# A change to a kernel

A Trainium2 kernel in raw Bass. Each change is traced through the code before it is run; then its result is given, and at the end why.

## The inputs

From the reference program:

~~~python
D_MODEL = 1024
BATCH = 1
SEQ = 256
DEPTH = 4
N_MIXERS = 3
N_FOX_LAYERS = (DEPTH + 2) // 3
N_HGRN_LAYERS = (DEPTH + 1) // 3
N_CONV_LAYERS = DEPTH // 3
FOX_HEADS = 16
FOX_HEAD_DIM = D_MODEL // FOX_HEADS
FOX_BLOCK = 128
FOX_IN_WIDTH = 3 * D_MODEL + FOX_HEADS
FORGET_BIAS_INIT = 1.0
HGRN_EXPAND = 128
HGRN_HEADS = D_MODEL // HGRN_EXPAND
HGRN_KEY_DIM = HGRN_EXPAND
HGRN_VAL_DIM = D_MODEL // HGRN_HEADS
HGRN_KEY_WIDTH = HGRN_HEADS * HGRN_KEY_DIM
HGRN_VAL_WIDTH = HGRN_HEADS * HGRN_VAL_DIM
HGRN_IN_WIDTH = 2 * HGRN_KEY_WIDTH + 2 * HGRN_VAL_WIDTH
HGRN_CHUNK = 64
CONV_WIDTH = 3
N_GROUPS = 4
EXPERTS_PER_GROUP = 8
N_EXPERTS = N_GROUPS * EXPERTS_PER_GROUP
TOP_K = 2
EXPERT_DIM = 256
DEEPNORM_ALPHA = (2 * DEPTH) ** 0.25
DEEPNORM_BETA = (8 * DEPTH) ** -0.25
LN_EPS = 1e-5
RMS_EPS = 1e-6
kernel_name = 'hybrid_fox_hgrn2_shortconv_hmoe_deepnorm'
_drawn_inputs = setup_inputs
def setup_inputs(seed: int = 0) -> dict:
    key = jax.random.key(seed)
    ks = jax.random.split(key, 22)
    d = D_MODEL
    return {
        'x': _normal(ks[0], (BATCH, SEQ, d), 1.0),
        'ln_mix_g': 1.0 + _normal(ks[1], (DEPTH, d), 0.02),
        'ln_mix_b': _normal(ks[2], (DEPTH, d), 0.02),
        'ln_ffn_g': 1.0 + _normal(ks[3], (DEPTH, d), 0.02),
        'ln_ffn_b': _normal(ks[4], (DEPTH, d), 0.02),
        'fox_w_in': _normal(ks[5], (N_FOX_LAYERS, d, FOX_IN_WIDTH), d ** -0.5),
        'fox_b_f': FORGET_BIAS_INIT + _normal(ks[6], (N_FOX_LAYERS, FOX_HEADS), 0.1),
        'fox_w_out': _normal(ks[7], (N_FOX_LAYERS, d, d), d ** -0.5 * DEEPNORM_BETA),
        'hgrn_w_in': _normal(ks[8], (N_HGRN_LAYERS, d, HGRN_IN_WIDTH), d ** -0.5),
        'hgrn_lb_logits': _normal(ks[9], (DEPTH, HGRN_KEY_WIDTH), 0.1),
        'hgrn_norm_g': 1.0 + _normal(ks[10], (N_HGRN_LAYERS, HGRN_VAL_DIM), 0.02),
        'hgrn_w_out': _normal(ks[11], (N_HGRN_LAYERS, HGRN_VAL_WIDTH, d), HGRN_VAL_WIDTH ** -0.5 * DEEPNORM_BETA),
        'conv_w_in': _normal(ks[12], (N_CONV_LAYERS, d, 3 * d), d ** -0.5),
        'conv_w': _normal(ks[13], (N_CONV_LAYERS, CONV_WIDTH, d), CONV_WIDTH ** -0.5),
        'conv_w_out': _normal(ks[14], (N_CONV_LAYERS, d, d), d ** -0.5 * DEEPNORM_BETA),
        'moe_w_group': _normal(ks[15], (DEPTH, d, N_GROUPS), d ** -0.5),
        'moe_b_group': _normal(ks[16], (DEPTH, N_GROUPS), 0.01),
        'moe_w_expert': _normal(ks[17], (DEPTH, d, N_EXPERTS), d ** -0.5),
        'moe_b_expert': _normal(ks[18], (DEPTH, N_EXPERTS), 0.01),
        'moe_w_gate': _normal(ks[19], (DEPTH, N_EXPERTS, d, EXPERT_DIM), d ** -0.5),
        'moe_w_up': _normal(ks[20], (DEPTH, N_EXPERTS, d, EXPERT_DIM), d ** -0.5),
        'moe_w_down': _normal(ks[21], (DEPTH, N_EXPERTS, EXPERT_DIM, d), EXPERT_DIM ** -0.5 * DEEPNORM_BETA),
    }
def setup_inputs(seed=0):
    import zlib
    import numpy as np
    out = dict(_drawn_inputs(seed))
    spreads = {}
    factors = {'fox_b_f': 3.877,
     'hgrn_lb_logits': 6.402,
     'hgrn_norm_g': 7.12,
     'moe_b_group': 8.0,
     'moe_b_expert': 8.0}
    for name, (base, spread) in spreads.items():
        noise = np.random.default_rng([zlib.crc32(name.encode()), seed]).standard_normal(out[name].shape)
        drawn = base * np.exp(spread * noise) if base else spread * noise
        out[name] = __import__('jax').numpy.asarray(drawn.astype(out[name].dtype))
    for name, factor in factors.items():
        out[name] = (out[name] * factor).astype(out[name].dtype)
    return out
~~~

## The kernel

This version passes the check below. Parts that the changes do not touch are left out, as marked.

~~~python
import math
from contextlib import ExitStack
import numpy as np
import concourse.bass as bass
from concourse import mybir
F32 = mybir.dt.float32
I32 = mybir.dt.int32
ACT = mybir.ActivationFunctionType
ALU = mybir.AluOpType
AX = mybir.AxisListType.X
P = 128
D = 1024
KD = D // P
T = 256
TC = T // P
DEPTH = 4
HEADS, HD = 16, 64
HH, HK = 8, 128
CW = 3
NG, EG = 4, 8
NE = NG * EG
ED = 256
FC = ED // P
HB = 512
NH = D // HB
# ... lines 26 to 28 left out
QE = 4
W = P // QE
NQ = NE // QE
NW = T // W
GU = 4
# ... lines 34 to 37 left out
SLOTS = RING + EARLY
# ... lines 39 to 50 left out
def slot_plan():
    at, nth, held = {}, {}, [0] * SLOTS
    order = list(range(RING))
    e0, e1, e2, e3, e4 = range(RING, SLOTS)
    def put(unit, slot):
        held[slot] += 1
        at[unit], nth[unit] = slot, held[slot]
# ... lines 58 to 61 left out
        cycle = {0: r[2:] + [e3, e4, e0, e2, e1] + r[:2],
                 1: r[4:] + r[:2] + [e0, e1, e2, e3, e4] + r[2:4],
                 2: [e1, e2, e3, e4] + r[2:] + [r[0], e0, r[1]]}[KINDS[l]]
        for v in range(NQ * QU):
            put(("moe", l, v), cycle[v % SLOTS])
        order = [s for s in (cycle * 2)[NQ * QU % SLOTS:][:SLOTS] if s < RING]
# ... lines 68 to 76 stand in the diff
        "tri": i <= j, "ones": np.ones((P, P)), "strict": i < j,
        "alpha": np.eye(P) * ALPHA,
        "causal": np.concatenate([(j > i) * BIG, np.zeros((P, P)), (j > i) * BIG], 1),
        "iota": np.broadcast_to(np.arange(W) + 1, (P, W)),
        "eps": np.full((P, 1), LN_EPS),
        "rev": np.broadcast_to(EG - np.arange(EG), (P, EG)),
    }
    spans, masks = [], []
    for m in LEVELS:
        block_i, block_j = i // (2 * m), j // (2 * m)
        mid = block_j * 2 * m + m
        later = (j >= mid) & (i >= mid) & (i <= j)
        earlier = (j < mid) & (i > j) & (i < mid)
        spans.append(later | earlier)
        masks.append((block_i == block_j) & (i < mid) & (j >= mid))
    parts["ident"] = np.eye(P)
    at, n = {}, 0
# ... lines 94 to 100 stand in the diff
O_AT = 10240
TABLES_AT = EARLY_AT + (EARLY - 1) * UNIT
AHEAD = 3
SOON = 6
class Fills:
    def __init__(self):
        self.no, self.bank, self.drains = {}, {}, {}
        self.of = {"A": 0, "V": 0}
        self.user, self.before = {}, {}
    def add(self, key, bank, drainers):
        self.no[key] = len(self.no) + 1
        self.bank[key], self.drains[key] = bank, []
        for d in drainers:
            self.of[d] += 1
            self.drains[key].append((d, self.of[d]))
        self.before[key] = self.user.get(bank)
        self.user[bank] = key
    def mark(self, name, banks):
        self.before[name] = [self.user[b] for b in banks if b in self.user]
# ... lines 120 to 123 left out
def plan():
    f = Fills()
    turn = [0]
    def rot(n, base=0):
        turn[0] += 1
        return base + turn[0] % n
    def transposed_x(j):
        for c, half in X_ORDER(j):
            f.add(("xT", j, c, half), rot(4), X_DRAINS(j, c, half))
    transposed_x(-1)
    for l in range(DEPTH):
        kind = KINDS[l]
        if kind == 0:
# ... lines 137 to 159 left out
            for c in range(TC):
                f.add(("oT", l, c, 1), rot(4), "AV"[c])
        elif kind == 1:
            for h in range(NH):
                for c in range(TC):
                    f.add(("fg", l, h, c), rot(8), "A")
            for h in range(NH):
                f.add(("lb", l, h), rot(8), "A")
            for m in range(4):
                f.add(("q", l, m), rot(8), "A")
            for c in range(TC):
                for half in range(2):
                    f.add(("kT", l, c, half), rot(8), "A")
            for name in "ig":
                for h in range(NH):
# ... lines 175 to 198 stand in the diff
            for c in range(TC):
                f.add(("oT", l, c, 1), 2 + c, "AV"[c])
        else:
            for name, drainer in (("b", "A"), ("c", "A"), ("h", "V")):
                for m in range(4):
                    f.add((name, l, m), rot(8), drainer)
        f.mark(("z banks", l), range(4, 8))
        transposed_x(2 * l)
        f.add(("logits", l), rot(4), "V")
        f.add(("rank", l), rot(4), "V")
# ... lines 209 to 212 left out
FILLS = plan()
def build(nc, a, out):
    with ExitStack() as ctx:
        def sb(name, shape, dt=F32):
            return ctx.enter_context(nc.sbuf_tensor(name, shape, dt))
        def sem(name):
            return ctx.enter_context(nc.semaphore(name))
# ... lines 220 to 225 left out
        extra = work[:, O_AT + TC * D:]
# ... lines 227 to 231 left out
        psum = ctx.enter_context(nc.psum_tensor("psum", [P, 8, HB], F32))
        def table(name):
            return const[:, CONST_AT[name][0]:CONST_AT[name][1]]
        ident, ones, tri, strict = (table(n) for n in ("ident", "ones", "tri", "strict"))
        ln_eps = table("eps")
        alpha_i, causal, iota, rev = (table(n) for n in ("alpha", "causal", "iota", "rev"))
        def region(t, at, shape):
            n = int(np.prod(shape))
            v = t[:, at:at + n]
            if len(shape) == 1:
                return v
            names = "abcd"[:len(shape)]
            spec = f"p ({' '.join(names)}) -> p {' '.join(names)}"
            return v.rearrange(spec, **{k: s for k, s in zip(names[:-1], shape[:-1])})
# ... lines 246 to 255 left out
        sm = region(extra, 0, [3, 384])
        pT = region(extra, 1152, [2, 384])
        psums = region(extra, 1920, [HEADS, TC])
        nmax = region(extra, 1952, [3, TC])
        rsum = region(extra, 1958, [2, TC])
        oT = region(work, 0, [KD, T])
        affine = region(work, EARLY_AT, [2, D])
        qT = region(work, 0, [HH, T])
        kT = region(work, 2048, [HH, T])
        fg = region(work, 4096, [TC, D])
        i_sb = region(work, 6144, [TC, D])
        sg_sb = region(work, 8192, [TC, D])
# ... lines 268 to 278 stand in the diff
        rms = region(small, 368, [TC, HH])
        bT = region(work, 0, [KD, T])
        PADT = T + CW - 1
        zT = region(work, 2048, [KD, PADT])
        yT = region(work, 2048 + KD * PADT, [KD, T])
# ... lines 284 to 318 left out
        gates = region(work, 4160, [TC, NE])
# ... lines 320 to 324 left out
        const_in, b_in, w_r_in, wf_in, taps_in, lb_in, cum_in, norm_in = (
            sem(n) for n in ("const_in", "b_in", "w_r_in", "wf_in", "taps_in", "lb_in", "cum_in", "norm_in"))
        x_in = [sem(f"x_in{c}") for c in range(TC)]
        affine_in, last_in, tables_in, spans_in = (sem(n) for n in ("affine_in", "last_in", "tables_in", "spans_in"))
        unit_in = [sem(f"unit_in{s}") for s in range(SLOTS)]
        part_in, half_in = [sem(f"part_in{s}") for s in range(1, PARTS)], sem("half_in")
        unit_used, half_ready = sem("unit_used"), sem("half_ready")
        bank_filled = sem("bank_filled")
        drained_by = {"A": sem("drained_act"), "V": sem("drained_dve")}
        x_ready, z_ready = [sem(f"x_ready{c}") for c in range(TC)], sem("z_ready")
        nmr_ready, last_ready = sem("nmr_ready"), sem("last_ready")
        var_ready, seed_ready = sem("var_ready"), sem("seed_ready")
        ones_set = sem("ones_set")
        dve_step, act_step = sem("dve_step"), sem("act_step")
        lfz_ready, lfe_ready, lf_ready = sem("lfz_ready"), sem("lfe_ready"), sem("lf_ready")
# ... lines 340 to 349 stand in the diff
        MOE = ("sel_ready", "gathered", "xw_ready", "silu_ready", "h_ready", "hT_filled", "hT_ready",
               "y0_ready", "y1_ready", "sel_made")
        first = {n: sem(f"{n}_1") for n in MOE}
        more = {n: sem(f"{n}_n") for n in MOE + ("combined", "shifted")}
        first["unit_used"], more["unit_used"] = unit_used, sem("unit_used_n")
        more_in = [sem(f"more_in{s}") for s in range(RING)]
        out_written = sem("out_written")
        def spare(sems):
            return FREE if sems is more else 0
        def filled(key):
            return bank_filled, FILLS.no[key]
        def drained(key, part=-1):
            engine, count = FILLS.drains[key][part]
            return drained_by[engine], count
        def nmr_count(j, c):
            return 3 * (j // 2) + (c + 1 if j % 2 == 0 else TC + 1)
        def bank(key, n=HB, at=0):
            return psum[:, FILLS.bank[key], at:at + n]
# ... lines 368 to 458 left out
        def _(pool):
# ... lines 460 to 473 left out
            def step(ins):
                steps[0] += 1
                ins.then_inc(pool_step, 1)
                pool.wait_ge(pool_step, steps[0])
            def norm_soon(l):
# ... lines 479 to 488 left out
                for c in range(TC):
                    o = o_sb[:, c, 0:SOON * HK].rearrange("p (h v) -> p h v", v=HK)
                    nc.gpsimd.tensor_tensor(o, o, rms[:, c, 0:SOON].unsqueeze(2).to_broadcast([P, SOON, HK]), ALU.mult).then_inc(on_soon, 1)
            pool.dma_start(affine_t[:].rearrange("p j g k -> p (j g k)"), a["affine"]).then_inc(affine_in, 16)
            for l in range(DEPTH):
# ... lines 494 to 502 left out
                if l:
                    pool.wait_ge(*filled(("logits", l - 1)))
# ... lines 505 to 508 left out
                if kind == 0:
                    nc.gpsimd.memset(qa[64:66, :, :], 1.0).then_inc(ones_set, 1)
                    pool.wait_ge(*drained(("f", l)))
                    nc.gpsimd.memset(ka[64:66, :, :], 1.0).then_inc(ones_set, 1)
                    pool.wait_ge(ones_set, 2 * (j + 1))
                    pool.wait_ge(*drained(("cum", l)))
# ... lines 515 to 527 stand in the diff
                    nc.gpsimd.memset(zT[:, :, 0:CW - 1], 0.0).then_inc(pad_set, 1)
            load_last_affine()
        @block.tensor
        def _(pe):
            for s in (first["hT_filled"], more["hT_filled"], more["unit_used"], more["combined"]):
                pe.sem_inc(s, FREE)
            pe.wait_ge(const_in, 16)
            def free(key):
                before = FILLS.before[key]
                for b in before if isinstance(before, list) else [before] if before else []:
                    for part in range(len(FILLS.drains[b])):
                        pe.wait_ge(*drained(b, part))
            def keep_busy(n, bank_no):
                for _ in range(n):
                    nc.tensor.matmul(psum[:, bank_no, :], ident, const[:, 0:HB], start=True, stop=True)
            def transposes(key, parts):
                free(key)
                for i, t in enumerate(parts):
                    last = nc.tensor.transpose(bank(key, P, i * P), t, ident)
                last.then_inc(bank_filled, 1)
# ... lines 548 to 557 left out
            def weights_unit(l, n, name, m0):
                pe.wait_ge(*landed("mix", l, n))
                w = slot("mix", l, n).rearrange("p (s k c) -> p s k c", s=HB // P, k=KD)
                for m in range(2):
                    key = (name, l, m0 + m)
                    free(key)
                    for s in range(2):
                        if (l, n) == (0, 0) and 2 * m + s:
                            pe.wait_ge(part_in[2 * m + s - 1], 16)
                        for k in range(KD):
# ... lines 568 to 570 left out
                            last = nc.tensor.matmul(bank(key, T, s * T), w[:, 2 * m + s, k, :], xT[:, k, :],
                                                    start=(k == 0), stop=(k == KD - 1))
                    last.then_inc(bank_filled, 1)
            def tokens_unit(l, n, name, h, chunks=range(TC)):
                pe.wait_ge(*landed("mix", l, n))
                w = slot("mix", l, n).rearrange("p (k c) -> p k c", k=KD)
                for c in chunks:
                    key = (name, l, h, c)
                    free(key)
                    for k in range(KD):
                        if n == 0:
                            wait_xT(2 * l - 1, c, k)
                        last = nc.tensor.matmul(bank(key), xT[:, k, c * P:(c + 1) * P], w[:, k, :],
# ... lines 584 to 590 left out
            def output_projection(l, lhs, between=None):
                for h in range(NH):
# ... lines 593 to 595 left out
                    for part in [range(KD // 2), range(KD // 2, KD)] if between and h == 0 else [range(KD)]:
                        if between and h == 0 and part[0]:
                            between()
                        for c in range(TC):
                            for k in part:
                                if (h, c) == (NH - 1, TC - 1) and k >= KD - 3 and k < KD - 1:
                                    x_transposes(2 * l, 0, k - (KD - 3))
                                last = nc.tensor.matmul(psum[:, 4 + NH * c + h, :], lhs[:, k, c * P:(c + 1) * P], w[:, k, :],
# ... lines 604 to 610 left out
            def attention(l, j):
# ... lines 612 to 645 left out
                for h in range(2, HEADS + 3):
# ... lines 647 to 652 left out
                    if 2 <= h < HEADS + 2:
# ... lines 654 to 657 left out
                        for i in range(3):
                            last = nc.tensor.transpose(bank(key, P, i * P), sm[:, g % 3, i * P:(i + 1) * P], ident)
# ... lines 660 to 678 left out
                pe.wait_ge(*drained(("oT", l, 0, 1)))
                pe.wait_ge(*drained(("oT", l, 1, 1)))
                output_projection(l, oT)
            def hgrn(l):
# ... lines 683 to 685 left out
                for h in range(NH):
                    free(("lb", l, h))
                    nc.tensor.matmul(bank(("lb", l, h)), ones, lb_diag.rearrange("p m k -> p (m k)")[:, h * HB:(h + 1) * HB],
                                     start=True, stop=True).then_inc(bank_filled, 1)
                for m in range(2):
                    weights_unit(l, 2 + m, "q", 2 * m)
                for c in range(TC):
                    for half in range(2):
                        pe.wait_ge(fg_ready, TC * half + c + 1)
                        transposes(("kT", l, c, half),
                                   [fg[:, c, (4 * half + i) * P:(4 * half + i + 1) * P] for i in range(4)])
                for m in range(2):
                    tokens_unit(l, 4 + m, "i", m)
                for m in range(2):
                    tokens_unit(l, 6 + m, "g", m)
                pe.wait_ge(*drained(("q", l, 3)))
                pe.wait_ge(log_ready, 4)
                pe.wait_ge(spans_in, 16)
# ... lines 704 to 734 stand in the diff
                                    last = nc.tensor.matmul(psum[at:at + m, FILLS.bank[key], at + m:at + 2 * m],
                                                            qk[:, g % 2, c, i, at:at + m],
                                                            qk[:, g % 2, c, i, at + m:at + 2 * m],
                                                            start=True, stop=True, skip_group_check=True)
                            last.then_inc(bank_filled, 1)
                        key = ("dg", l, g)
                        free(key)
                        for c in range(TC):
                            last = nc.tensor.matmul(bank(key, P, c * P), kT[:, g, c * P:(c + 1) * P],
                                                    qT[:, g, c * P:(c + 1) * P], start=True, stop=True)
                        last.then_inc(bank_filled, 1)
                    if h >= 2:
                        g = h - 2
# ... lines 748 to 754 stand in the diff
                        nc.tensor.matmul(bank(key, P, P), scT[:, g % 2, 1, :], ih[1],
                                         start=False, stop=True).then_inc(bank_filled, 1)
                    if h == HH:
                        for c in range(TC):
                            pe.wait_ge(on_soon, c + 1)
                            o_transposes(l, c, 0)
                        free(("z banks", l, 0))
                        residual([0])
                free(("z banks", l, 1))
                residual([1])
                def last_heads():
                    for c in range(TC):
                        pe.wait_ge(on_ready, c + 1)
                        o_transposes(l, c, 1)
                    pe.wait_ge(*drained(("oT", l, 0, 1)))
                    pe.wait_ge(*drained(("oT", l, 1, 1)))
                pe.wait_ge(*drained(("oT", l, 1, 0)))
# ... lines 772 to 780 left out
            def gather(sems, n, par, half, to=1):
# ... lines 782 to 784 left out
                for i in range(4):
                    for c in range(TC):
                        xk = x[:, c, (4 * half + i) * P:(4 * half + i + 1) * P]
                        last = nc.tensor.matmul(psum[:, to, i * P:(i + 1) * P], xk, sel[:, par, c, :],
                                                start=(c == 0), stop=(c == TC - 1))
                last.then_inc(sems["gathered"], 1)
            def quad(sems, n, par, slots, ahead, last_quad):
                pe.wait_ge(sems["h_ready"], n + FREE)
                for u in range(GU):
# ... lines 794 to 800 left out
                    for kk in range(KD // GU):
                        k = u * (KD // GU) + kk
                        for e in range(QE):
                            rows = slice(W * e, W * (e + 1))
                            last = nc.tensor.matmul(psum[rows, 0, :].rearrange("p (t f) -> p t f", t=2),
# ... lines 806 to 815 left out
                for c in range(TC):
                    last = nc.tensor.transpose(psum[:, 3, (FC + c) * P:(FC + c + 1) * P], selg[:, par, c, :], ident)
# ... lines 818 to 909 left out
        def _(act):
            steps = [0]
            def step(ins):
                steps[0] += 1
                ins.then_inc(act_step, 1)
                act.wait_ge(act_step, steps[0])
            def drain(key, dst, src, func=ACT.Copy, **kw):
                act.wait_ge(*filled(key))
                nc.scalar.activation(dst, src, func, **kw).then_inc(drained_by["A"], 1)
# ... lines 919 to 943 left out
            def normalised(j, c, halves):
                act.wait_ge(nmr_ready, nmr_count(j, c))
                for h in halves:
                    nc.scalar.activation(x[:, c, h * HB:(h + 1) * HB], psum[:, 4 + NH * c + h, :], ACT.Identity,
                                         scale=rstd[:, c:c + 1], bias=nmr[:, c:c + 1]).then_inc(x_ready[c], 1)
# ... lines 949 to 961 left out
            def attention(l, j):
# ... lines 963 to 968 left out
                for m in range(4):
                    key = ("q", l, m)
                    act.wait_ge(*filled(key))
                    for s in range(2):
                        ins = nc.scalar.activation(qa[0:HD, 4 * m + s:4 * m + s + 3:2, :],
# ... lines 974 to 979 left out
                def weigh(h):
                    act.wait_ge(nmax_ready, j * HEADS + h + 1)
                    for c in range(TC):
                        cols = slice(0, P) if c == 0 else slice(P, 3 * P)
                        e = sm[:, h % 3, cols]
                        ins = nc.scalar.activation(e, e, ACT.Exp, scale=-1.0,
                                                   bias=nmax[:, h % 3, c:c + 1], accum_out=psums[:, h, c:c + 1])
                    ins.then_inc(p_ready, 1)
                for h in range(NH):
                    for c in range(TC):
# ... lines 990 to 992 left out
                        drain(("v", l, h, c), v_sb[:, c, h * HB:(h + 1) * HB], bank(("v", l, h, c)))
                for h in range(2, HEADS + 2):
                    drain(("PT", l, h - 2), pT[:, h % 2, :], bank(("PT", l, h - 2), 3 * P))
# ... lines 996 to 998 left out
            def hgrn(l):
                for h in range(NH):
                    for c in range(TC):
                        drain(("fg", l, h, c), fg[:, c, h * HB:(h + 1) * HB], bank(("fg", l, h, c)), ACT.Sigmoid)
                nc.scalar.preload_act_table_set("natural_log")
                for h in range(NH):
                    key, cols = ("lb", l, h), slice(h * HB, (h + 1) * HB)
                    act.wait_ge(*filled(key))
                    nc.scalar.activation(lbs[:, 1, cols], bank(key), ACT.Copy, scale=-1.0, bias=1.0)
                    nc.scalar.activation(lbs[:, 0, cols], bank(key), ACT.Copy).then_inc(drained_by["A"], 1)
                for m in range(4):
                    drain(("q", l, m), qT[:, 2 * m:2 * m + 2, :], bank(("q", l, m)).rearrange("p (m t) -> p m t", m=2))
# ... lines 1011 to 1018 stand in the diff
                    for h in range(NH):
                        for c in range(TC):
                            drain((name, l, h, c), to[:, c, h * HB:(h + 1) * HB], bank((name, l, h, c)), func)
                nc.scalar.preload_act_table_set("natural_log_exp_and_others")
# ... lines 1023 to 1032 stand in the diff
                        inverse_roots(ssq[:, :, 0:SOON], ssq_t[:, :, 0:SOON], rms[:, :, 0:SOON], ssqe_ready, 1, rms_seed)
                    if h >= 2:
                        g = h - 2
                        act.wait_ge(*filled(("pv", l, g)))
                        act.wait_ge(ssq_ready, g)
                        for c in range(TC):
                            ins = nc.scalar.activation(square[:, c, :], bank(("pv", l, g), P, c * P), ACT.Square,
                                                       accum_out=ssq[:, c, g:g + 1])
                        ins.then_inc(ssq_ready, 1)
                        if h == HH:
                            o_drains(l, [(0, 0), (1, 0)])
                late = slice(SOON, HH)
                inverse_roots(ssq[:, :, late], ssq_t[:, :, late], rms[:, :, late], ssqe_ready, 2, rms_seed)
                o_drains(l, [(0, 1)])
            def convolution(l):
                act.wait_ge(pad_set, 1)
                for name, to in (("b", bT), ("c", zT[:, :, CW - 1:PADT])):
                    for m in range(4):
                        drain((name, l, m), to[:, 2 * m:2 * m + 2, :], bank((name, l, m)).rearrange("p (m t) -> p m t", m=2))
            def tokens(l, sems, n, par, half, at=1):
                act.wait_ge(sems["gathered"], n * 2 + half + 1)
                for i in range(4):
                    ins = scaled(2 * l, 4 * half + i, xw[:, 4 * half + i, :], psum[:, at, i * P:(i + 1) * P])
                ins.then_inc(sems["xw_ready"], 1)
# ... lines 1057 to 1104 left out
        def _(dve):
            v = nc.vector
            steps = [0]
            def step(ins):
                steps[0] += 1
                ins.then_inc(dve_step, 1)
                dve.wait_ge(dve_step, steps[0])
# ... lines 1112 to 1132 left out
                v.tensor_copy(oT[:, 4:8, P:T], bank(key).rearrange("p (k t) -> p k t", k=4)).then_inc(drained_by["V"], 1)
# ... lines 1134 to 1193 left out
            def attention(l, j):
# ... lines 1195 to 1204 left out
                for m in range(4):
                    key = ("k", l, m)
                    dve.wait_ge(*filled(key))
                    for s in range(2):
                        ins = v.tensor_copy(ka[0:HD, 4 * m + s:4 * m + s + 3:2, :],
# ... lines 1210 to 1215 left out
                v.tensor_scalar(cum[0:HEADS, 1, :], c16, -1.0, None, ALU.mult).then_inc(drained_by["V"], 1)
                if l == 0:
                    lower_bounds()
                for h in range(HEADS + 3):
# ... lines 1220 to 1225 left out
                        v.tensor_tensor(s, causal, bank(key, 3 * P), ALU.subtract).then_inc(drained_by["V"], 1)
# ... lines 1227 to 1229 left out
                    if h >= 3:
# ... lines 1231 to 1235 left out
                        for c in range(TC):
                            ins = v.tensor_scalar(o_sb[:, c, g * HD:(g + 1) * HD], bank(key, HD, c * P + (g % 2) * HD),
# ... lines 1238 to 1251 left out
            def hgrn(l):
# ... lines 1253 to 1255 left out
                for h in range(NH):
                    for c in range(TC):
                        f, cols = fg[:, c, h * HB:(h + 1) * HB], slice(h * HB, (h + 1) * HB)
                        dve.wait_ge(*drained(("fg", l, h, c)))
                        dve.wait_ge(*drained(("lb", l, h)))
                        step(v.tensor_tensor(f, f, lbs[:, 1, cols], ALU.mult))
                        v.tensor_tensor(f, f, lbs[:, 0, cols], ALU.add).then_inc(fg_ready, 1)
                dve.wait_ge(norm_in, 16)
                for h in range(NH):
                    for c in range(TC):
                        g = sg_sb[:, c, h * HB:(h + 1) * HB].rearrange("p (h v) -> p h v", v=HK)
                        dve.wait_ge(*drained(("g", l, h, c)))
                        v.tensor_tensor(g, g, norm_g.unsqueeze(1).to_broadcast([P, 4, HK]), ALU.mult).then_inc(sg_ready, 1)
                dve.wait_ge(sg_ready, 4)
# ... lines 1270 to 1301 stand in the diff
                        dve.wait_ge(*filled(key))
                        dve.wait_ge(ssq_ready, g + 1)
                        cols = slice(g * HK, (g + 1) * HK)
                        v.tensor_tensor(o_sb[:, :, cols], bank(key, T).rearrange("p (c v) -> p c v", c=TC),
                                        sg_sb[:, :, cols], ALU.mult).then_inc(drained_by["V"], 1)
                dve.wait_ge(*drained(key))
                late = slice(SOON, HH)
# ... lines 1309 to 1313 left out
                for c in range(TC):
                    o = o_sb[:, c, SOON * HK:].rearrange("p (h v) -> p h v", v=HK)
                    v.tensor_tensor(o, o, over(rms[:, c, late], HK), ALU.mult).then_inc(on_ready, 1)
                o_drains(l)
            def convolution(l):
                dve.wait_ge(taps_in, 16 * CW)
                dve.wait_ge(pad_set, 1)
                for m in range(4):
                    key = ("h", l, m)
                    two = slice(2 * m, 2 * m + 2)
                    dve.wait_ge(*drained(("c", l, m)))
                    dve.wait_ge(*filled(key))
# ... lines 1326 to 1329 left out
                    for w in range(CW):
                        for k in (2 * m, 2 * m + 1):
                            z, tap = zT[:, k, w:w + T], taps[:, w, k:k + 1]
                            if w == 0:
                                ins = v.tensor_scalar(yT[:, k, :], z, tap, None, ALU.mult)
                            else:
                                ins = v.scalar_tensor_tensor(out=yT[:, k, :], in0=z, scalar=tap, in1=yT[:, k, :],
# ... lines 1337 to 1339 left out
            def first_best(*searches):
                for part in range(5):
                    for of, n, largest, at, ranks, onehot in searches:
                        if part == 0:
                            ins = v.tensor_reduce(largest, of, AX, ALU.max)
                        elif part == 1:
                            ins = v.tensor_tensor(ranks, of, over(largest, n), ALU.is_equal)
                        elif part == 2:
                            back = rev[:, 0:n].unsqueeze(1).unsqueeze(1).to_broadcast([P, TC, of.shape[2], n])
                            ins = v.tensor_tensor(ranks, ranks, back, ALU.mult)
                        elif part == 3:
                            ins = v.tensor_reduce(at, ranks, AX, ALU.max)
                        else:
                            ins = v.tensor_tensor(onehot, ranks, over(at, n), ALU.is_equal)
# ... lines 1354 to 1380 left out
                v.tensor_reduce(cmax, bank(key, NE, 2 * NE), AX, ALU.max).then_inc(drained_by["V"], 1)
# ... lines 1382 to 1471 left out
        both = moe[:, :GU].reshape(NQ, GU, P, 2, QE, KD // GU, ED)
# ... lines 1473 to 1495 left out
~~~

## The check

Each version is built for the chip and then run in the instruction-level simulator with its race detector on. The run must end, and the outputs must be finite and agree with the reference within bounds. A version can fail by a data race, a semaphore race, a deadlock, NaN or inf, wrong values, a read of memory that it has not written, or a refusal by the build. The simulator fills memory that was never written with NaN and refuses most reads of bytes that still belong to an earlier tile.

## Change 1, to the kernel above

~~~diff
--- before.py
+++ after.py
@@ -68,9 +68,10 @@
     return at, nth
 SLOT_OF, NTH = slot_plan()
 LEVELS = [64, 32, 16, 8, 4, 2, 1]
-NL = len(LEVELS) + 1
 DIRECT = 3
-NM = NL - DIRECT
+SUMMED = 5
+CROSS, TWO, ONE, NL = SUMMED, SUMMED + 1, SUMMED + 2, SUMMED + 3
+NM = len(LEVELS) - DIRECT
 def constants():
     i, j = np.arange(P)[:, None], np.arange(P)[None, :]
     parts = {
@@ -94,7 +95,7 @@
     for name, a in parts.items():
         at[name] = (n, n + a.shape[1])
         n += a.shape[1]
-    tables = np.concatenate(spans + [i > j] + [sum(masks[:DIRECT + 1])] + masks[DIRECT + 1:], 1).astype(np.float32)
+    tables = np.concatenate(spans[:SUMMED] + [i > j] + [sum(masks[:DIRECT + 1])] + masks[DIRECT + 1:], 1).astype(np.float32)
     return np.concatenate([np.asarray(a, np.float32) for a in parts.values()], 1), at, tables
 CONST, CONST_AT, TABLES = constants()
 EARLY_AT = 4688
@@ -175,24 +176,23 @@
                     for c in range(TC):
                         f.add((name, l, h, c), rot(8), "A")
             for h in range(HH):
-                for c in range(TC):
-                    for b in range(2):
-                        f.add(("E", l, h, c, b), rot(8), "A")
+                for b in range(3):
+                    f.add(("E", l, h, b), b, "A")
                 if h:
-                    f.add(("X", l, h - 1), rot(8), "A")
+                    f.add(("X", l, h - 1), 3, "A")
                     for c in range(TC):
-                        f.add(("sc", l, h - 1, c), rot(8), "V")
-                    f.add(("dg", l, h - 1), rot(8), "V")
+                        f.add(("sc", l, h - 1, c), 4 + c, "V")
+                    f.add(("dg", l, h - 1), 6, "V")
                 if h >= 2:
-                    f.add(("pv", l, h - 2), rot(8), "V")
+                    f.add(("pv", l, h - 2), 7, "V")
             h = HH - 1
-            f.add(("X", l, h), 0, "A")
+            f.add(("X", l, h), 3, "A")
             for c in range(TC):
-                f.add(("sc", l, h, c), 1 + c, "V")
-            f.add(("dg", l, h), 3, "V")
-            f.add(("pv", l, h - 1), 6, "V")
+                f.add(("sc", l, h, c), c, "V")
+            f.add(("dg", l, h), 2, "V")
+            f.add(("pv", l, h - 1), 7, "V")
             for c in range(TC):
-                f.add(("oT", l, c, 0), 7 * (1 - c), "A")
+                f.add(("oT", l, c, 0), 6 - 3 * c, "A")
             f.mark(("z banks", l, 0), range(4, 6))
             f.add(("pv", l, h), 1, "V")
             f.mark(("z banks", l, 1), range(6, 8))
@@ -268,11 +268,12 @@
         lbs = region(work, O_AT, [2, D])
         lb_diag = region(work, 6144, [KD, P])
         tables = region(work, TABLES_AT, [TABLES.shape[1]])
-        spans, masks = tables[:, 0:NL * P], tables[:, NL * P:]
+        spans = tables[:, 0:(SUMMED + 1) * P]
+        masks = tables[:, (SUMMED + 1) * P:]
         qk = region(extra, 0, [2, TC, NL, P])
-        masked = region(extra, 4096, [NM, P])
-        scT = region(extra, 5120, [2, 3, P])
-        square = region(extra, 5888, [TC, P])
+        scT = region(extra, 4096, [2, 3, P])
+        square = region(extra, 4864, [TC, P])
+        fT = region(extra, 5120, [HH, T])
         norm_g = region(small, 384, [HK])
         ssq = region(small, 336, [TC, HH])
         ssq_t = region(small, 352, [TC, HH])
@@ -340,10 +341,11 @@
         nmax_ready, p_ready = sem("nmax_ready"), sem("p_ready")
         fg_ready, log_ready = sem("fg_ready"), sem("log_ready")
         lbx_ready, lbe_ready, diag_ready = sem("lbx_ready"), sem("lbe_ready"), sem("diag_ready")
-        sg_ready, qd_ready, kd_ready, sc_ready, ssq_ready, on_ready = (
-            sem(n) for n in ("sg_ready", "qd_ready", "kd_ready", "sc_ready", "ssq_ready", "on_ready"))
+        sg_ready, qd_ready, kd_ready, ssq_ready, on_ready = (
+            sem(n) for n in ("sg_ready", "qd_ready", "kd_ready", "ssq_ready", "on_ready"))
         ssqe_ready, rms_seed = sem("ssqe_ready"), sem("rms_seed")
         on_soon, pool_step = sem("on_soon"), sem("pool_step")
+        odd_ready, level_picked = sem("odd_ready"), sem("level_picked")
         pad_set, y_conv = sem("pad_set"), sem("y_conv")
         dge_ready, ege_ready, picked_ready, most_ready = (sem(n) for n in ("dge_ready", "ege_ready", "picked_ready", "most_ready"))
         rank_ready = sem("rank_ready")
@@ -515,13 +517,21 @@
                     pool.dma_start(qa[65:66, :, :], cum[0:HEADS, 0:1, :]).then_inc(cum_in, 16)
                     pool.dma_start(ka[64:65, :, :], cum[0:HEADS, 1:2, :]).then_inc(cum_in, 16)
                 elif kind == 1:
+                    pool.wait_ge(log_ready, 4)
                     for h in range(HH):
-                        pool.wait_ge(*drained(("E", l, h, TC - 1, 1)))
-                        for i, m in enumerate(LEVELS):
+                        fours = lambda t: t.rearrange("p c (b r) -> p c b r", r=4)
+                        k, f = (t[:, h, :].rearrange("p (c t) -> p c t", c=TC) for t in (kT, fT))
+                        e = fours(qk[:, h % 2, :, TWO, :])
+                        if h >= 2:
+                            pool.wait_ge(*filled(("sc", l, h - 2, TC - 1)))
+                        nc.gpsimd.tensor_tensor(e[:, :, :, 0], fours(k)[:, :, :, 0], fours(f)[:, :, :, 1], ALU.mult)
+                        nc.gpsimd.tensor_copy(e[:, :, :, 1], fours(k)[:, :, :, 1])
+                        pool.wait_ge(*drained(("E", l, h, 2)))
+                        for i, m in enumerate(LEVELS[:SUMMED]):
                             e = qk[:, h % 2, :, i, :].rearrange("p c (b s m) -> p c b s m", s=2, m=m)[:, :, :, 0, :]
                             k = kT[:, h, :].rearrange("p (c b s m) -> p c b s m", c=TC, s=2, m=m)[:, :, :, 0, :]
                             nc.gpsimd.tensor_tensor(e, e, k, ALU.mult)
-                        e = qk[:, h % 2, 0, NL - 1, :]
+                        e = qk[:, h % 2, 0, CROSS, :]
                         nc.gpsimd.tensor_tensor(e, e, kT[:, h, 0:P], ALU.mult).then_inc(kd_ready, 1)
                     norm_soon(l)
                 else:
@@ -704,31 +714,32 @@
                 pe.wait_ge(*drained(("i", l, 1, 1)))
                 for h in range(HH + 2):
                     if h < HH:
+                        lfh = [fg[:, c, h * P:(h + 1) * P] for c in range(TC)]
                         for c in range(TC):
-                            for b in range(2):
-                                key = ("E", l, h, c, b)
-                                free(key)
-                                lfh = fg[:, c, h * P:(h + 1) * P]
-                                if b == 0 or c == 0:
-                                    last = nc.tensor.matmul(bank(key), lfh, spans[:, b * HB:(b + 1) * HB], start=True, stop=True)
-                                else:
-                                    nc.tensor.matmul(bank(key, 3 * P), lfh, spans[:, HB:HB + 3 * P], start=True, stop=True)
-                                    last = nc.tensor.matmul(bank(key, P, 3 * P), lfh, tri, start=True, stop=True)
-                                last.then_inc(bank_filled, 1)
+                            key = ("E", l, h, c)
+                            free(key)
+                            nc.tensor.matmul(bank(key), lfh[c], spans[:, 0:HB], start=True, stop=True).then_inc(bank_filled, 1)
+                        key = ("E", l, h, 2)
+                        free(key)
+                        nc.tensor.matmul(bank(key, 2 * P), lfh[0], spans[:, HB:HB + 2 * P], start=True, stop=True)
+                        nc.tensor.matmul(bank(key, P, 2 * P), lfh[1], spans[:, HB:HB + P], start=True, stop=True)
+                        nc.tensor.matmul(bank(key, P, 3 * P), lfh[1], tri, start=True, stop=True).then_inc(bank_filled, 1)
                     if 1 <= h <= HH:
                         g = h - 1
                         pe.wait_ge(qd_ready, g + 1)
                         pe.wait_ge(kd_ready, g + 1)
                         key = ("X", l, g)
                         free(key)
-                        nc.tensor.matmul(bank(key, P), qk[:, g % 2, 0, NL - 1, :], qk[:, g % 2, 1, NL - 1, :],
+                        nc.tensor.matmul(bank(key, P), qk[:, g % 2, 0, CROSS, :], qk[:, g % 2, 1, CROSS, :],
                                          start=True, stop=True).then_inc(bank_filled, 1)
                         for c in range(TC):
                             key = ("sc", l, g, c)
                             free(key)
-                            for i in range(DIRECT, NL - 1):
+                            for at, i in enumerate((DIRECT, DIRECT + 1, TWO)):
                                 kk = qk[:, g % 2, c, i, :]
-                                nc.tensor.matmul(bank(key, P, (i - DIRECT) * P), kk, kk, start=True, stop=True)
+                                nc.tensor.matmul(bank(key, P, at * P), kk, kk, start=True, stop=True)
+                            nc.tensor.matmul(bank(key, P, 3 * P)[:, 1::2], kT[:, g, c * P:(c + 1) * P], qk[:, g % 2, c, ONE, 1::2],
+                                             start=True, stop=True)
                             for i, m in enumerate(LEVELS[:DIRECT]):
                                 for b in range(P // (2 * m)):
                                     at = 2 * m * b
@@ -748,7 +759,7 @@
                         key = ("pv", l, g)
                         free(key)
                         pe.wait_ge(*drained(("X", l, g)))
-                        pe.wait_ge(sc_ready, TC * (g + 1))
+                        pe.wait_ge(*drained(("dg", l, g)))
                         ih = [i_sb[:, c, g * P:(g + 1) * P] for c in range(TC)]
                         nc.tensor.matmul(bank(key, P), scT[:, g % 2, 0, :], ih[0], start=True, stop=True)
                         nc.tensor.matmul(bank(key, P, P), scT[:, g % 2, 2, :], ih[0], start=True, stop=False)
@@ -1011,8 +1022,11 @@
                 for c in range(TC):
                     for half in range(2):
                         key = ("kT", l, c, half)
-                        drain(key, kT[:, 4 * half:4 * half + 4, c * P:(c + 1) * P],
-                              bank(key).rearrange("p (k t) -> p k t", k=4), ACT.Copy, scale=-1.0, bias=1.0)
+                        act.wait_ge(*filled(key))
+                        heads, tokens = slice(4 * half, 4 * half + 4), slice(c * P, (c + 1) * P)
+                        gates = bank(key).rearrange("p (k t) -> p k t", k=4)
+                        nc.scalar.activation(fT[:, heads, tokens], gates, ACT.Copy)
+                        nc.scalar.activation(kT[:, heads, tokens], gates, ACT.Copy, scale=-1.0, bias=1.0).then_inc(drained_by["A"], 1)
                         f = fg[:, c, half * HB:(half + 1) * HB]
                         nc.scalar.activation(f, f, ACT.Ln).then_inc(log_ready, 1)
                 for name, to, func in (("i", i_sb, ACT.Copy), ("g", sg_sb, ACT.Silu)):
@@ -1023,10 +1037,10 @@
                 for h in range(HH + 2):
                     if h < HH:
                         for c in range(TC):
-                            for b in range(2):
-                                key = ("E", l, h, c, b)
-                                drain(key, qk[:, h % 2, c, 4 * b:4 * b + 4, :],
-                                      bank(key).rearrange("p (i t) -> p i t", i=4), ACT.Exp)
+                            key = ("E", l, h, c)
+                            drain(key, qk[:, h % 2, c, 0:4, :], bank(key).rearrange("p (i t) -> p i t", i=4), ACT.Exp)
+                        key = ("E", l, h, 2)
+                        drain(key, qk[:, h % 2, :, 4:6, :], bank(key).rearrange("p (c i t) -> p c i t", c=TC, i=2), ACT.Exp)
                     if 1 <= h <= HH:
                         drain(("X", l, h - 1), scT[:, (h - 1) % 2, 2, :], bank(("X", l, h - 1), P))
                     if h == HH:
@@ -1270,32 +1284,40 @@
                 dve.wait_ge(spans_in, 16)
                 for h in range(HH + 2):
                     if h < HH:
-                        dve.wait_ge(*drained(("E", l, h, TC - 1, 1)))
-                        for i, m in enumerate(LEVELS):
+                        fours = lambda t: t.rearrange("p c (b r) -> p c b r", r=4)
+                        q, f = (t[:, h, :].rearrange("p (c t) -> p c t", c=TC) for t in (qT, fT))
+                        two, one = qk[:, h % 2, :, TWO, :], qk[:, h % 2, :, ONE, :]
+                        if h >= 2:
+                            dve.wait_ge(*filled(("sc", l, h - 2, TC - 1)))
+                        v.tensor_tensor(one[:, :, 1::2], q[:, :, 1::2], f[:, :, 1::2], ALU.mult).then_inc(odd_ready, 1)
+                        v.tensor_tensor(fours(two)[:, :, :, 2], fours(q)[:, :, :, 2], fours(f)[:, :, :, 2], ALU.mult)
+                        dve.wait_ge(odd_ready, h + 1)
+                        v.tensor_tensor(fours(two)[:, :, :, 3], fours(one)[:, :, :, 3], fours(f)[:, :, :, 2], ALU.mult)
+                        dve.wait_ge(*drained(("E", l, h, 2)))
+                        for i, m in enumerate(LEVELS[:SUMMED]):
                             e = qk[:, h % 2, :, i, :].rearrange("p c (b s m) -> p c b s m", s=2, m=m)[:, :, :, 1, :]
                             q = qT[:, h, :].rearrange("p (c b s m) -> p c b s m", c=TC, s=2, m=m)[:, :, :, 1, :]
                             v.tensor_tensor(e, e, q, ALU.mult)
-                        e = qk[:, h % 2, 1, NL - 1, :]
+                        e = qk[:, h % 2, 1, CROSS, :]
                         v.tensor_tensor(e, e, qT[:, h, P:T], ALU.mult).then_inc(qd_ready, 1)
                     if 1 <= h <= HH:
                         g = h - 1
-                        for c in range(TC):
-                            dve.wait_ge(sc_ready, TC * g + c)
-                            key = ("sc", l, g, c)
-                            dve.wait_ge(*filled(key))
-                            v.tensor_tensor(masked[:, 0:NM - 1, :], bank(key).rearrange("p (i t) -> p i t", i=NM - 1),
-                                            masks[:, 0:(NM - 1) * P].rearrange("p (i t) -> p i t", i=NM - 1),
-                                            ALU.mult).then_inc(drained_by["V"], 1)
-                            dve.wait_ge(*filled(("dg", l, g)))
-                            ins = v.tensor_tensor(masked[:, NM - 1, :], bank(("dg", l, g), P, c * P), ident, ALU.mult)
-                            if c == TC - 1:
-                                ins.then_inc(drained_by["V"], 1)
-                                dve.wait_ge(*drained(("dg", l, g)))
+                        to = scT[:, g % 2, 0:TC, :]
+                        at = FILLS.bank["sc", l, g, 0]
+                        tiles = psum[:, at:at + TC, :].rearrange("p c (i t) -> p c i t", i=NM)
+                        both = lambda t: t.unsqueeze(1).to_broadcast([P, TC, P])
+                        dve.wait_ge(*filled(("sc", l, g, TC - 1)))
+                        v.tensor_tensor(to, tiles[:, :, 0, :], both(masks[:, 0:P]), ALU.mult).then_inc(level_picked, 1)
+                        for i in range(1, NM):
+                            dve.wait_ge(level_picked, (NM - 1) * g + i)
+                            ins = v.copy_predicated(to, both(masks[:, i * P:(i + 1) * P].bitcast(I32)), tiles[:, :, i, :])
+                            if i < NM - 1:
+                                ins.then_inc(level_picked, 1)
                             else:
-                                step(ins)
-                                dve.wait_ge(*drained(key))
-                            v.tensor_reduce(scT[:, g % 2, c, :], masked.rearrange("p i t -> p t i"), AX,
-                                            ALU.add).then_inc(sc_ready, 1)
+                                ins.then_inc(drained_by["V"], TC)
+                        dve.wait_ge(*drained(("sc", l, g, TC - 1)))
+                        dve.wait_ge(*filled(("dg", l, g)))
+                        v.copy_predicated(to, both(ident.bitcast(I32)), bank(("dg", l, g), T).rearrange("p (c t) -> p c t", c=TC)).then_inc(drained_by["V"], 1)
                     if h >= 2:
                         g = h - 2
                         key = ("pv", l, g)
~~~

### Trace

1. The diff, hunk by hunk.
- Constants: `SUMMED = 5`, CROSS/TWO/ONE = 5/6/7, NL = 8 still, NM = 7-3 = 4. TABLES becomes 5 spans + `i > j` + 4 masks = 10·128 = 1280 columns (was 12·128).
- `plan()`: E has three fills per head in banks 0,1,2; X in 3, sc in 4,5, dg in 6, pv in 7. The last head uses X 3, sc 0,1, dg 2, pv(6) 7, oT 6 and 3, pv(7) 1.
- Regions: `masked` goes; scT at 4096, square at 4864, new `fT` at 5120 in `extra`.
- Semaphores: `sc_ready` goes; `odd_ready` and `level_picked` come.
- Pool: writes rows 0 and 1 of TWO; level loop cut to five; cross product on CROSS.
- PE: three E fills, sc tiles 8, 4, TWO, ONE; pv waits on dg's drain.
- ACT: the kT drain also writes fT; E drains to slots 0:4 and 4:6.
- DVE: builds ONE and TWO; masking by `copy_predicated` into scT.

2. Algebra of the two cheap levels. For m = 2 the old span gives k0·f1, k1, q2·f2, q3·f2·f3 in each four. Pool writes column 0 as k·f[1] and column 1 as k. DVE writes column 2 as q·f[2], and column 3 as `fours(one)[3]`·f[2] = q3·f3·f2. For m = 1 the pair (i even, j = i+1) needs k_i·q_j·f_j, which is kT against ONE at odd columns. The transposed bank holds f itself, since fg is transposed before its in-place Ln, so fT = f and kT = 1-f. The values agree.

3. Tables and masks. `spans` ends at 768 and `masks` covers the remaining four tiles: levels 64 to 8 summed, then 4, 2, 1. The sc tiles are 8 (with the direct blocks 64, 32, 16 laid over it), 4, TWO, ONE, in the same order. The masks and ident are mutually disjoint, so predicated overwrites equal the old sum. E bank 2 holds c0 [span 4, i>j] and c1 [span 4, tri], matching `(c i t)` into slots 4:6.

4. Are there unwritten bytes in sc's tile 3? The ONE matmul writes only `[:, 1::2]`, while DVE reads all 128 columns. Banks 4 and 5 received whole-bank z matmuls in layer 0 (`psum[:, 4 + NH * c + h, :]`), and for g = 7 banks 0 and 1 received whole E tiles. The even columns are therefore stale but written and finite, and `masks` for level 1 selects only odd j. The Trainium skill's PSUM page says `first_mm` clears bits, not data, so the old data stays readable. ONE's even columns are never written in SBUF, but every read of ONE is `1::2` or column 3.

5. Does PE order match the plan? Trip h = 0: E0, E1, E2. Trip 3: E(3) ×3, X(2), sc(2) ×2, dg(2), pv(1). Trip 8: X(7), sc(7), dg(7), pv(6), then oT banks 6 and 3. Trip 9: pv(7). Both lists agree. ACT drains E ×3 then X, as planned. DVE adds TC = 2 on the last sc predicate, then 1 for dg, then 1 for pv: again the planned count. Both sc counts rise together, after both banks are read.

6. Bank reuse. sc(7,0) in bank 0 waits on E(7,0); dg(7) in bank 2 on E(7,2); oT c0 in bank 6 on dg(6); oT c1 in bank 3 on X(7); pv(7) in bank 1 on sc(7,1). The z marks see sc(6) for banks 4,5, and oT c0 with pv(6) for 6,7. The later oT pair in banks 2 and 3 follows dg(7) and the earlier oT c1. ACT's square of pv finishes before DVE's read by `ssq_ready`. No two engines share a bank unordered.

7. Removed `sc_ready`: what now guards scT? DVE's first write to it for g follows `filled(("sc", l, g, TC - 1))`, issued at PE trip g+1, after pv(g-2) at trip g; matmuls complete in program order per the skill's TensorE page. For reads, pv waits on X's drain and on dg's drain, the last predicate. The four in-place steps chain on `level_picked`: for g = 0 waits at 1, 2, 3, where the first multiply and i = 1, 2 each add one. For g = 1 waits are 4, 5, 6, with 3 per head. The ident step waits on the sc drain. Each read-after-write on DVE has its semaphore, which the VectorE page requires.

8. Is qk overwritten too early? TWO and ONE for h share parity with h-2; DVE and Pool both wait on `filled(("sc", l, h - 2, TC - 1))`, whose increment sits on the last direct matmul, after TWO and ONE are read. E drains for h need fill E(h), later on PE than sc(h-2). Before column 3, `odd_ready` h+1 is waited. Pool's two new instructions touch distinct columns and DVE's others, and kd_ready comes after them in each core's order. Only one HGRN layer exists, so the counters start at 0.

9. fT: who writes it before its first read? ACT writes it just before the kT drain. Pool waits `log_ready` 4, each Ln following its fT copy on a FIFO engine; DVE has waited on the g drains, later counts of the same ACT semaphore. Space: extra starts at 10240+2048 = 12288, so fT is 17408 to 19456. Taking 4096 elements per unit (the weight rearrange's 4·8·128), the tables start at 4688+4·4096 = 21072: no overlap. scT ends at 4864, square at 5120. The slot under fT held layer-0 expert weights, consumed before this layer's x existed. Its next load's wait is in left-out lines; square in the same slot lives longer than fT, whose reads end before sc(7).

10. Could the loop deadlock? PE trip h needs qd_ready and kd_ready = h, produced at DVE and Pool trip h-1, which need only E(h-1) and sc(h-3). DVE trip h waits E(h), which PE fills before X(h-1). The pv(h-2) wait on dg(h-2) is met in DVE trip h-1. All point backwards.

11. Operand legality. `copy_predicated` takes an SBUF mask viewed as I32 (1.0 is nonzero), one PSUM input spanning two banks, and an SBUF output, all at partition 0. Pool touches only SBUF. The strided PSUM output writes 64 fp32 columns in one bank. An increment of 2 on a compute instruction is the least familiar form; no printed line shows it refused.

12. Weighing: no fault was found. The riskiest new access is DVE's read of tile 3 with unwritten even columns; earlier full-bank writes and the level-1 mask close it. Residual doubt lies in the left-out slot-load waits and in the builder's treatment of `copy_predicated` and the increment of 2. The forecast is that the version will pass.

Verdict before the run: it passes the check (chance of passing: 82 in 100).

### Result

The version passed the check. It also gave the right result on a Trainium2 chip.

## Why change 1 passed

A near version deadlocked:

~~~text
DeadlockException: Deadlock detected!
simulate(): machine quiescent with 54 timeline(s) still parked — deadlock:
  core 0 I-279: parked on SemWait { wait: SyncWait { sync_type: semaphore, id: 131, ant_name: Some("bank_filled"), wait_mode: sem_ge_imm, wait_value: Some(170), wait_reg: None }, receive_overhead_ns: 0 }
  core 0 I-2862: parked on SemWait { wait: SyncWait { sync_type: semaphore, id: 133, ant_name: Some("drained_dve"), wait_mode: sem_ge_imm, wait_value: Some(55), wait_reg: None }, receive_overhead_ns: 29 }
[cut]
~~~

From that version to this one:

~~~diff
--- before.py
+++ after.py
@@ -1310,5 +1310,5 @@
                         v.tensor_tensor(to, tiles[:, :, 0, :], both(masks[:, 0:P]), ALU.mult).then_inc(level_picked, 1)
                         for i in range(1, NM):
-                            dve.wait_ge(level_picked, NM * g + i)
+                            dve.wait_ge(level_picked, (NM - 1) * g + i)
                             ins = v.copy_predicated(to, both(masks[:, i * P:(i + 1) * P].bitcast(I32)), tiles[:, :, i, :])
                             if i < NM - 1:
~~~

The easiest break was the in-place chain that builds `scT`. Each `v.copy_predicated(to, ...)` writes, where its mask is set, into the same tiles that the multiply and the earlier copies wrote. The chain therefore counts `level_picked`. With NM = 4, the multiply and the copies for i = 1 and 2 each add one. The copy for i = 3 increments the DVE drain semaphore instead, so each head adds three.

`dve.wait_ge(level_picked, (NM - 1) * g + i)` matches this: 1, 2, 3 for g = 0 and 4, 5, 6 for g = 1. The near version used `NM * g + i`. At g = 1 it waits for 5 while three old increments plus the new multiply give 4, and only instructions behind that wait can add more.

DVE then never drains `sc` and `dg` of g = 1. The message's parked waits on `drained_dve` >= 55 and `bank_filled` >= 170 are likely an instruction behind those missing drains and one behind the fills PE no longer makes. The message is cut and prints no `level_picked` wait. The count rule comes from the code.

The trace in hindsight. The forecast was right. Step 7 decided it, recounting three increments per head and waits 1, 2, 3 then 4, 5, 6.

Two statements are false. Step 4: "ONE's even columns are never written in SBUF": as bytes, the ONE tile of parity 0, c = 0 lies at `extra` 896 to 1024, inside `sm` (0 to 1152), which layer 0's attention writes. Step 10: "which need only E(h-1) and sc(h-3)": DVE trip h-1 also waits on `odd_ready`, and queues behind the previous trip's `level_picked` waits, where the near version stopped.

Step 9 rested on an unprinted UNIT and unseen slot-load waits. The pass settles for this build the doubts about `copy_predicated` and the increment of 2; the chip run gave the right result.

To carry over. When a chain of in-place DVE steps is ordered by a counting semaphore, count the increments one trip really makes and check that the wait's per-trip stride equals it at the second trip, since the first trip hides a wrong stride.
